# A change to a kernel

A Trainium2 kernel in Tile. Each change is traced through the code before it is run; then its result is given, and at the end why.

## The inputs

From the reference program:

~~~python
D_MODEL = 1024
BATCH = 1
SEQ = 1024
DEPTH = 1
CHUNK = 64
N_MEM = 256
GDN_HEAD_DIM = 128
GDN_WIDTH = D_MODEL
GDN_HEADS = GDN_WIDTH // GDN_HEAD_DIM
CONV_WIDTH = 4
GLA_HEADS = 4
GLA_KEY_WIDTH = D_MODEL // 2
GLA_VAL_WIDTH = D_MODEL
GLA_KEY_DIM = GLA_KEY_WIDTH // GLA_HEADS
GLA_VAL_DIM = GLA_VAL_WIDTH // GLA_HEADS
GLA_GATE_RANK = 16
GLA_GATE_TAU = 16.0
XATTN_HEADS = 4
XATTN_HEAD_DIM = D_MODEL // XATTN_HEADS
D_FF = 4 * D_MODEL
NORM_EPS = 1e-6
IN_SIZES = (GDN_WIDTH, GDN_WIDTH, GDN_WIDTH, GDN_WIDTH, GDN_HEADS, GDN_HEADS,
            GLA_KEY_WIDTH, GLA_KEY_WIDTH, GLA_VAL_WIDTH, GLA_VAL_WIDTH, GLA_GATE_RANK,
            D_MODEL, D_MODEL)
IN_WIDTH = 4 * GDN_WIDTH + 2 * GDN_HEADS + 2 * GLA_KEY_WIDTH + 2 * GLA_VAL_WIDTH + GLA_GATE_RANK + 2 * D_MODEL
kernel_name = "hybrid_gdn_gla_gated_merge_xattn_sqrelu"
_drawn_inputs = setup_inputs
def setup_inputs(seed: int = 0) -> dict:
    key = jax.random.key(seed)
    ks = iter(jax.random.split(key, 32))
    nrm = lambda shape, scale: jax.random.normal(next(ks), shape, jnp.float32) * scale
    gain = lambda n: 1.0 + nrm((DEPTH, n), 0.02)
    a_log = jnp.log(jax.random.uniform(next(ks), (DEPTH, GDN_HEADS), jnp.float32, 1.0, 16.0))
    dt = jnp.exp(jax.random.uniform(next(ks), (DEPTH, GDN_HEADS), jnp.float32, np.log(1e-3), np.log(1e-1)))
    dt_bias = dt + jnp.log(-jnp.expm1(-dt))
    return {
        "x": nrm((BATCH, SEQ, D_MODEL), 1.0),
        "mem": nrm((BATCH, N_MEM, D_MODEL), 1.0),
        "norm_mix_g": gain(D_MODEL),
        "w_in": nrm((DEPTH, D_MODEL, IN_WIDTH), D_MODEL ** -0.5),
        "gdn_conv_w": nrm((DEPTH, CONV_WIDTH, 3 * GDN_WIDTH), CONV_WIDTH ** -0.5),
        "gdn_a_log": a_log,
        "gdn_dt_bias": dt_bias,
        "gdn_norm_g": gain(GDN_HEAD_DIM),
        "gla_w_gate2": nrm((DEPTH, GLA_GATE_RANK, GLA_KEY_WIDTH), GLA_GATE_RANK ** -0.5),
        "gla_b_gate": nrm((DEPTH, GLA_KEY_WIDTH), 0.1),
        "gla_norm_g": gain(GLA_VAL_DIM),
        "w_branch_gdn": nrm((DEPTH, GDN_WIDTH, D_MODEL), GDN_WIDTH ** -0.5),
        "w_branch_gla": nrm((DEPTH, GLA_VAL_WIDTH, D_MODEL), GLA_VAL_WIDTH ** -0.5),
        "w_out": nrm((DEPTH, D_MODEL, D_MODEL), D_MODEL ** -0.5),
        "norm_xattn_g": gain(D_MODEL),
        "norm_mem_g": gain(D_MODEL),
        "xattn_wq": nrm((DEPTH, D_MODEL, D_MODEL), D_MODEL ** -0.5),
        "xattn_wk": nrm((DEPTH, D_MODEL, D_MODEL), D_MODEL ** -0.5),
        "xattn_wv": nrm((DEPTH, D_MODEL, D_MODEL), D_MODEL ** -0.5),
        "xattn_wo": nrm((DEPTH, D_MODEL, D_MODEL), D_MODEL ** -0.5),
        "norm_mlp_g": gain(D_MODEL),
        "mlp_w1": nrm((DEPTH, D_MODEL, D_FF), D_MODEL ** -0.5),
        "mlp_w2": nrm((DEPTH, D_FF, D_MODEL), D_FF ** -0.5),
        "norm_final_g": 1.0 + nrm((D_MODEL,), 0.02),
    }
def setup_inputs(seed=0):
    import zlib
    import numpy as np
    out = dict(_drawn_inputs(seed))
    spreads = {}
    factors = {'norm_mix_g': 3.325,
     'gdn_norm_g': 8.0,
     'gla_b_gate': 3.995,
     'gla_norm_g': 8.0,
     'norm_xattn_g': 8.0,
     'norm_mem_g': 8.0,
     'norm_mlp_g': 14.066,
     'norm_final_g': 8.426}
    for name, (base, spread) in spreads.items():
        noise = np.random.default_rng([zlib.crc32(name.encode()), seed]).standard_normal(out[name].shape)
        drawn = base * np.exp(spread * noise) if base else spread * noise
        out[name] = __import__('jax').numpy.asarray(drawn.astype(out[name].dtype))
    for name, factor in factors.items():
        out[name] = (out[name] * factor).astype(out[name].dtype)
    return out
~~~

## The kernel

This version passes the check below. Parts that the changes do not touch are left out, as marked.

~~~python
from collections import deque
from contextlib import ExitStack
import numpy as np
import concourse.bass as bass
import concourse.tile as tile
from concourse import mybir
from concourse.masks import make_identity
F32 = mybir.dt.float32
F32R = mybir.dt.float32r
AF = mybir.ActivationFunctionType
ALU = mybir.AluOpType
AX = mybir.AxisListType
MUL, ADD, SUB = ALU.mult, ALU.add, ALU.subtract
P = 128
D = 1024
T = 1024
NB = 8
MEM = 256
GH = 8
LH = 4
XH = 4
EPS = 1e-6
HALF = 512
NEG = -1.0e30
URGENT = 4000
NFILL = 5
EARLY = 2
def c3(t):
    return t.rearrange("p (c t) -> p c t", t=P)
def bcol(t, n):
    return t.rearrange("p (c t) -> p c t", t=1).broadcast_to([P, t.shape[1], n])
class Layer:
    def __init__(self, ctx, tc, a):
        self.ctx, self.tc, self.nc, self.a = ctx, tc, tc.nc, a
        self.n = 0
        self.dense = deque()
    def name(self, s):
        self.n += 1
        return f"{s}_{self.n}"
    def pool(self, ctx, name, side, bufs=1):
        return ctx.enter_context(self.tc.tile_pool(name=name, bufs=bufs, side=side, reuse_waits="tile"))
    def til(self, pool, shape, tag, dt=F32, bufs=None):
        kw = {} if bufs is None else {"bufs": bufs}
        return pool.tile(list(shape), dt, tag=tag, name=self.name(tag), **kw)
    def psd(self):
        return self.ps.tile([P, HALF], F32, tag="d", name=self.name("pd"), bufs=4)
    def pss(self):
        return self.ps.tile([P, HALF], F32, tag="s", name=self.name("ps"), bufs=4)
    def urgent(self):
        return self.tc.high_priority(offset=URGENT)
    def push(self, name, gen):
        self.dense.append((name, gen))
    def fill(self, n):
        while n > 0 and self.dense:
            try:
                next(self.dense[0][1])
                n -= 1
            except StopIteration:
                self.dense.popleft()
    def until(self, name):
        while any(k == name for k, _ in self.dense):
            self.fill(1)
    def drain(self):
        while self.dense:
            self.fill(1)
    def mm3(self, out, pairs):
        nc = self.nc
        n = len(pairs)
        for i, ((lh, ll), (rh, rl)) in enumerate(pairs):
            nc.tensor.matmul(out, lh, rh, start=(i == 0), stop=False)
            yield
            nc.tensor.matmul(out, lh, rl, start=False, stop=False)
            yield
            nc.tensor.matmul(out, ll, rh, start=False, stop=(i == n - 1))
            yield
    def all3(self, out, pairs):
        for _ in self.mm3(out, pairs):
            pass
    def pairs_fm(self, w, c0, act, half, m=P, ks=range(NB)):
        hi, lo = act[half]
        return [((w[0][:, k, c0:c0 + m], w[1][:, k, c0:c0 + m]), (hi[:, k, :], lo[:, k, :])) for k in ks]
    def pairs_tm(self, act, tb, w, ks=range(NB)):
        hi, lo = act[tb // 4]
        ts = slice((tb % 4) * P, (tb % 4 + 1) * P)
        return [((hi[:, k, ts], lo[:, k, ts]), (w[0][:, k, :], w[1][:, k, :])) for k in ks]
    def g_fm(self, getw, cols, act, evict, m=P, halves_first=False):
        w = getw()
        n = len(cols)
        for i in range(2 * n):
            j, half = (i % n, i // n) if halves_first else (i // 2, i % 2)
            pt = self.psd()
            yield from self.mm3(pt[:m], self.pairs_fm(w, cols[j], act, half, m))
            with self.urgent():
                evict(j, half, pt)
    def rsqrt(self, pool, v, n):
        nc = self.nc
        y = self.til(pool, [P, 8], "rs_y", bufs=2)[:, :n]
        t = self.til(pool, [P, 8], "rs_t", bufs=2)[:, :n]
        o = self.til(pool, [P, 8], "rs_o", bufs=3)[:, :n]
        nc.gpsimd.tensor_tensor(y, v, self.mhalf[:, :n], ALU.pow)
        nc.vector.tensor_tensor(t, y, y, MUL)
        nc.vector.tensor_tensor(t, t, v, MUL)
        nc.vector.tensor_scalar(t, t, -0.5, 1.5, MUL, ADD)
        nc.vector.tensor_tensor(o, y, t, MUL)
        return o
    def split(self, raw, hi, lo, lo_eng=None):
        nc = self.nc
        nc.scalar.activation(hi, raw, AF.Copy)
        (lo_eng or nc.gpsimd).tensor_tensor(lo, raw, hi.bitcast(F32), SUB)
    def wunit(self, wp, src, shape, lo_eng=None, bufs=2, raws=3):
        nc = self.nc
        with self.urgent():
            hi = self.til(wp, [P] + shape, "whi", F32R, bufs=bufs)
            lo = self.til(wp, [P] + shape, "wlo", F32R, bufs=bufs)
            st = shape[0] // 2
            for i in range(2):
                s = (slice(None), slice(i * st, (i + 1) * st))
                raw = self.til(wp, [P, st] + shape[1:], "raw", bufs=raws)
                nc.sync.dma_start(raw, src[s])
                self.split(raw, hi[s], lo[s], lo_eng)
        return hi, lo
    def transpose4(self, srcs):
        pt = self.pss()
        for i, s in enumerate(srcs):
            self.nc.tensor.transpose(pt[:, i * P:(i + 1) * P], s, self.ident)
        return pt
    def slot(self, name, shape=(2, NB, HALF), dt=F32R):
        pool = self.bp if name[0] == "A" else self.bp2
        return self.til(pool, (P,) + shape, name, dt, bufs=1)
    def act(self, name):
        t = self.slot(name)
        return t[:, 0], t[:, 1]
    def colsum(self, out, src, n):
        for i in range(n):
            self.nc.tensor.matmul(out[:, i:i + 1], src[:, i * P:(i + 1) * P], self.ones, start=True, stop=True)
    def rms_cols(self, pool, acc, n, scale=1.0 / D):
        pt = self.pss()
        self.colsum(pt, acc, n)
        v = self.til(pool, [P, 16], "n_v", bufs=2)[:, :n]
        self.nc.vector.tensor_scalar(v, pt[:, :n], scale, EPS, MUL, ADD)
        return self.rsqrt(pool, v, n)
    def rows_of(self, r, n):
        pt = self.pss()
        for i in range(n):
            self.nc.tensor.matmul(pt[:, i * P:(i + 1) * P], r[:, i:i + 1].broadcast_to([P, P]), self.ident,
                                  start=True, stop=True)
        return pt
    def sumsq_add(self, pool, acc, blk, src, eng, tag, bufs):
        nc = self.nc
        if blk == 0:
            nc.scalar.activation(acc, src, AF.Square)
            return
        q = self.til(pool, [P, HALF], tag, bufs=bufs)[:, :src.shape[1]]
        nc.scalar.activation(q, src, AF.Square)
        eng.tensor_tensor(acc, acc, q, ADD)
    def scaled_split(self, pool, src, g, rb, hi, lo, lo_eng, tag, bufs):
        q = self.til(pool, [P, HALF], tag, bufs=bufs)
        self.nc.vector.scalar_tensor_tensor(q, src, g, rb, MUL, MUL)
        self.split(q, hi, lo, lo_eng)
    def consts(self):
        nc, a = self.nc, self.a
        cp = self.cp = self.pool(self.ctx, "const", "left")
        self.ident = self.til(cp, [P, P], "ident")
        make_identity(self.tc.nc, self.ident)
        self.mhalf = self.til(cp, [P, 16], "mhalf")
        nc.vector.memset(self.mhalf, -0.5)
        self.ones = self.til(cp, [P, 1], "ones")
        nc.vector.memset(self.ones, 1.0)
        cols = self.til(cp, [P, 56], "cols")
        with self.urgent():
            nc.sync.dma_start(cols, a["cols"])
        self.g_mix, self.g_x = cols[:, 0:8], cols[:, 8:16]
        self.g_mem, self.g_mlp = cols[:, 16:24], cols[:, 24:32]
        self.b_gate, self.g_fin = cols[:, 32:36], cols[:, 48:56]
        self.a_log, self.dt_bias = cols[:, 39:40], cols[:, 40:41]
        gh = self.til(cp, [P, 3], "ghalf")
        nc.vector.tensor_scalar(gh, cols[:, 36:39], 0.5, None, MUL)
        self.g_gdn, self.g_gla = gh[:, 0:1], gh[:, 1:3]
        self.convw = self.til(cp, [P, 24, 4], "convw")
        nc.sync.dma_start(self.convw, a["convw"])
        self.tm = self.til(cp, [P, NB, 2, GH], "tm")
        self.geg = self.til(cp, [P, NB, GH], "geg")
        self.gneg = self.til(cp, [P, NB, GH], "gneg")
    def phase0(self, wp):
        nc, a = self.nc, self.a
        with ExitStack() as ctx:
            sp = self.pool(ctx, "p0", "right")
            mraw = self.til(sp, [P, NB, MEM], "mraw", bufs=1)
            mT = self.til(sp, [P, 2, NB, MEM], "mT", F32R, bufs=1)
            with self.urgent():
                for i in range(2):
                    nc.sync.dma_start(mraw[:, 4 * i:4 * i + 4], a["memT"][:, 4 * i:4 * i + 4])
                for k in range(NB):
                    g = self.g_mem[:, k:k + 1]
                    nc.scalar.activation(mT[:, 0, k], mraw[:, k], AF.Copy, scale=g)
                    nc.vector.scalar_tensor_tensor(mT[:, 1, k], mraw[:, k], g, mT[:, 0, k].bitcast(F32), MUL, SUB)
            xs = []
            def load_x(half):
                x = self.til(sp, [P, NB, HALF], "x", bufs=2)
                with self.urgent():
                    for k in range(0, NB, 2):
                        nc.sync.dma_start(x[:, k:k + 2], a["xT"][:, k:k + 2, half * HALF:(half + 1) * HALF])
                xs.append(x)
            def sums(src, w):
                acc = self.til(sp, [P, HALF], "acc", bufs=3)[:, :w]
                with self.urgent():
                    for k in range(NB):
                        self.sumsq_add(sp, acc, k, src[:, k], nc.vector, "sq", 2)
                return acc
            kv, rm = {}, []
            def project(which, u):
                if u == 0:
                    kv[which] = self.til(sp, [P, 2, NB, MEM], "kv", F32R, bufs=1)
                dst = kv[which]
                w = self.wunit(wp, a[which][u], [NB, 256], nc.vector)
                for j in range(2):
                    pt = self.psd()
                    js = slice(j * P, (j + 1) * P)
                    yield from self.mm3(pt[:, :MEM], [((w[0][:, k, js], w[1][:, k, js]),
                                                       (mT[:, 0, k], mT[:, 1, k])) for k in range(NB)])
                    o = u * 2 + j
                    with self.urgent():
                        nc.scalar.activation(dst[:, 0, o, :], pt[:, :MEM], AF.Copy)
                        nc.vector.tensor_tensor(dst[:, 1, o, :], pt[:, :MEM], dst[:, 0, o, :].bitcast(F32), SUB)
            def fold_q(h):
                kT = kv["wk"]
                w = self.wunit(wp, a["wqT"][h], [2, 1024], nc.vector)
                for fb in range(0, NB, 2):
                    pt = self.psd()
                    for j in range(2):
                        fs = slice((fb + j) * P, (fb + j + 1) * P)
                        yield from self.mm3(pt[:, j * MEM:(j + 1) * MEM],
                                            [((w[0][:, k, fs], w[1][:, k, fs]),
                                              (kT[:, 0, 2 * h + k, :], kT[:, 1, 2 * h + k, :])) for k in range(2)])
                    with self.urgent():
                        st = self.til(sp, [P, 2, MEM], "gst", bufs=3)
                        for j in range(2):
                            nc.vector.tensor_tensor(st[:, j, :], pt[:, j * MEM:(j + 1) * MEM], rm[1], MUL)
                        nc.sync.dma_start(self.Gd[h][:, fb:fb + 2, :], st)
            def fold_o(h):
                vT = kv["wv"]
                w = self.wunit(wp, a["wo"][h], [2, 1024])
                for mb in range(2):
                    ms = slice(mb * P, (mb + 1) * P)
                    for half in range(2):
                        pt = self.psd()
                        s = slice(half * HALF, (half + 1) * HALF)
                        yield from self.mm3(pt, [((vT[:, 0, 2 * h + k, ms], vT[:, 1, 2 * h + k, ms]),
                                                  (w[0][:, k, s], w[1][:, k, s])) for k in range(2)])
                        with self.urgent():
                            st = self.til(sp, [P, 2, MEM], "gst", bufs=3)
                            nc.scalar.activation(st.rearrange("p a b -> p (a b)"), pt, AF.Copy, scale=rm[0][:, mb:mb + 1])
                            for j in range(2):
                                nc.sync.dma_start(self.Ud[half * 2 + j][:, 2 * h + mb, :], st[:, j, :])
            def x_norm(half, acc):
                r = self.rms_cols(sp, acc, 4)
                self.fill(16)
                rb = self.rows_of(r, 4)
                hi, lo = self.hT[half]
                for k in range(NB):
                    with self.urgent():
                        self.scaled_split(sp, xs[half][:, k], self.g_mix[:, k:k + 1], rb, hi[:, k], lo[:, k],
                                          nc.gpsimd if k % 2 else nc.vector, "sx", 4)
            for u in range(4):
                self.push(f"K{u}", project("wk", u))
                if u == 1:
                    self.push_gate(wp, sp, 0, 2, "gst", 3, 3)
            for h in range(XH):
                self.push(f"Q{h}", fold_q(h))
            for u in range(4):
                self.push(f"V{u}", project("wv", u))
                self.push(f"O{u}", fold_o(u))
                if u == 1:
                    self.push_gate(wp, sp, 2, 2, "gst", 3, 3)
            self.fill(1)
            load_x(0)
            acc = [sums(xs[0], HALF)]
            self.until("K0")
            self.fill(1)
            load_x(1)
            self.fill(11)
            x_norm(0, acc[0])
            acc.append(sums(xs[1], HALF))
            macc = sums(mraw, MEM)
            self.until("K1")
            self.fill(8)
            x_norm(1, acc[1])
            self.until("g0")
            rm.append(self.rms_cols(sp, macc, 2))
            self.until("K2")
            pt = self.rows_of(rm[0], 2)
            rm.append(self.til(sp, [P, MEM], "rmb", bufs=1))
            nc.scalar.activation(rm[1], pt[:, :MEM], AF.Copy)
            self.drain()
    def log1p(self, e, w):
        nc = self.nc
        nc.scalar.activation(w, e, AF.Copy, bias=1.0)
        nc.vector.scalar_tensor_tensor(e, w, 1.0, e, SUB, SUB)
        nc.scalar.activation(w, w, AF.Ln)
        nc.vector.tensor_tensor(w, w, e, SUB)
    def g_small(self, wp, sp):
        nc = self.nc
        sm = self.sm = self.til(sp, [96, T], "sm", bufs=1)
        def evict(j, half, pt):
            nc.scalar.activation(sm[:, half * HALF:(half + 1) * HALF], pt[:96], AF.Copy)
        return self.g_fm(lambda: self.wunit(wp, self.a["w_small"], [NB, 96]), [0], self.hT, evict, m=96)
    def decay_rows(self, sp):
        nc, sm = self.nc, self.sm
        y = self.til(sp, [P, T], "g1")[:8]
        e = self.til(sp, [P, T], "g1")[:8]
        l = self.til(sp, [P, T], "g1")[:8]
        nc.scalar.activation(y, sm[0:8], AF.Identity, bias=self.dt_bias[:8])
        nc.scalar.activation(e, y, AF.Abs)
        nc.scalar.activation(e, e, AF.Exp, scale=-1.0)
        self.log1p(e, l)
        nc.vector.scalar_tensor_tensor(l, y, 0.0, l, ALU.max, ADD)
        na = self.til(sp, [P, 1], "na", bufs=1)[:8]
        nc.scalar.activation(na, self.a_log[:8], AF.Exp)
        nc.vector.tensor_scalar(l, l, na, -1.0, MUL, MUL)
        gb = self.til(sp, [P, T], "g1")[:64]
        nc.gpsimd.memset(gb, 0.0)
        nc.vector.tensor_tensor_scan(gb[0:8], self.mask[:8], l, 0.0, MUL, ADD)
        nc.sync.dma_start(self.gcd, gb[0:8])
        nc.scalar.activation(gb[32:40], sm[32:40], AF.Tanh, scale=0.5)
        nc.vector.tensor_scalar(gb[32:40], gb[32:40], 0.5, 0.5, MUL, ADD)
        return gb
    def decay_cols(self, gb):
        nc = self.nc
        pt = self.pss()
        for c in range(NB):
            nc.tensor.transpose(pt[:, c * 64:(c + 1) * 64], gb[:, c * P:(c + 1) * P], self.ident[:64, :64])
        nc.vector.tensor_copy(self.tm, pt.rearrange("p (a b c) -> p a b c", b=2, c=32)[:, :, :, 0:GH])
        nc.scalar.activation(self.geg, self.tm[:, :, 0], AF.Exp)
        nc.vector.tensor_scalar(self.gneg, self.geg, -1.0, None, MUL)
    def push_gla_qk(self, wp, sp, h):
        nc = self.nc
        qk = [self.til(sp, [P, T], "qk", bufs=3) for _ in range(2)]
        def evict(j, half, pt):
            nc.scalar.activation(qk[j][:, half * HALF:(half + 1) * HALF], pt, AF.Copy,
                                 scale=(float(P) ** -0.5, 1.0)[j])
        self.push(f"qk{h}", self.g_fm(lambda: self.wunit(wp, self.a["w_gla"][3 * h], [NB, 256]),
                                      [0, P], self.hT, evict))
        return qk
    def push_gla_v(self, wp, sp, h):
        nc = self.nc
        v = self.til(sp, [P, NB, 256], "v", bufs=1)
        def gen():
            w = self.wunit(wp, self.a["w_gla"][3 * h + 1], [NB, 256])
            for g in range(4):
                pt = self.psd()
                for j in range(2):
                    yield from self.mm3(pt[:, j * 256:(j + 1) * 256], self.pairs_tm(self.hT, g * 2 + j, w))
                with self.urgent():
                    nc.scalar.activation(v[:, g * 2:g * 2 + 2, :], pt.rearrange("p (a b) -> p a b", a=2), AF.Copy)
        self.push(f"v{h}", gen())
        return v
    def push_gla_r(self, wp, sp, h):
        nc = self.nc
        sr = self.til(sp, [P, 2, T], "sr", bufs=1)
        def evict(j, half, pt):
            s = slice(half * HALF, (half + 1) * HALF)
            th = self.til(sp, [P, HALF], "th", bufs=1)
            nc.scalar.activation(th, pt, AF.Tanh, scale=0.5)
            nc.vector.scalar_tensor_tensor(sr[:, j, s], th, 1.0, pt, ADD, MUL)
        self.push(f"r{h}", self.g_fm(lambda: self.wunit(wp, self.a["w_gla"][3 * h + 2], [NB, 256]),
                                     [0, P], self.hT, evict))
        return sr
    def gla_gate(self, sp, h):
        nc = self.nc
        zb = self.til(sp, [P, T], "g1")
        for half in range(2):
            s = slice(half * HALF, (half + 1) * HALF)
            pt = self.pss()
            nc.tensor.matmul(pt, self.w2g[:, h * P:(h + 1) * P], self.sm[:, s], start=True, stop=True)
            nc.scalar.activation(zb[:, s], pt, AF.Identity, bias=self.b_gate[:, h:h + 1])
        e = self.til(sp, [P, T], "g1")
        l = self.til(sp, [P, T], "g1")
        nc.scalar.activation(e, zb, AF.Abs)
        nc.scalar.activation(e, e, AF.Exp, scale=-1.0)
        self.log1p(e, l)
        nc.vector.scalar_tensor_tensor(l, zb, 0.0, l, ALU.min, SUB)
        bc = self.til(sp, [P, T], "bc", bufs=1)
        nc.vector.tensor_tensor_scan(bc, self.mask, l, 0.0, MUL, ADD)
        return bc
    def gla_prep(self, sp, qk, bc):
        nc = self.nc
        sc = 1.0 / 16.0
        qT, kT = qk
        c64 = lambda t: t.rearrange("p (c t) -> p c t", t=64)
        ext = lambda: self.til(sp, [P, T], "ex", bufs=4)
        qd, kd, xc = ext(), ext(), ext()
        nc.vector.tensor_tensor(c64(qd), c64(bc), c64(bc)[:, :, 32:33].broadcast_to([P, 16, 64]), SUB)
        nc.scalar.activation(kd, qd, AF.Exp, scale=-sc)
        nc.scalar.activation(qd, qd, AF.Exp, scale=sc)
        nc.vector.tensor_tensor(qd, qT, qd, MUL)
        nc.vector.tensor_tensor(kd, kT, kd, MUL)
        ref = c3(bc)[:, :, 63:64].broadcast_to([P, NB, 64])
        nc.vector.tensor_tensor(c3(xc)[:, :, 0:64], ref, c3(bc)[:, :, 0:64], SUB)
        nc.vector.tensor_tensor(c3(xc)[:, :, 64:128], c3(bc)[:, :, 64:128], ref, SUB)
        nc.scalar.activation(xc, xc, AF.Exp, scale=sc)
        nc.vector.tensor_tensor(c3(xc)[:, :, 0:64], c3(kT)[:, :, 0:64], c3(xc)[:, :, 0:64], MUL)
        nc.vector.tensor_tensor(c3(xc)[:, :, 64:128], c3(qT)[:, :, 64:128], c3(xc)[:, :, 64:128], MUL)
        ek = ext()
        nc.vector.tensor_tensor(c3(ek), c3(bc)[:, :, 127:128].broadcast_to([P, NB, P]), c3(bc), SUB)
        nc.scalar.activation(ek, ek, AF.Exp, scale=sc)
        nc.vector.tensor_tensor(kT, kT, ek, MUL)
        eb = ext()
        nc.scalar.activation(eb, bc, AF.Exp, scale=sc)
        nc.vector.tensor_tensor(qT, qT, eb, MUL)
        ge = self.til(sp, [P, NB], "ge", bufs=2)
        nc.vector.tensor_copy(ge, c3(eb)[:, :, 127])
        return qd, kd, xc, ge
    def gla_scores(self, sp, qd, kd, xc, kdec):
        nc = self.nc
        AT = self.til(sp, [P, NB, P], "AT", bufs=1)
        nc.gpsimd.memset(AT[64:128, :, 0:64], 0.0)
        for g in range(2):
            pt = self.pss()
            p3 = c3(pt)
            for j in range(4):
                o = (g * 4 + j) * P
                nc.tensor.matmul(p3[0:64, j, 0:64], kd[:, o:o + 64], qd[:, o:o + 64], start=True, stop=True)
                nc.tensor.matmul(p3[0:64, j, 64:128], xc[:, o:o + 64], xc[:, o + 64:o + 128], start=True, stop=True)
                nc.tensor.matmul(p3[64:128, j, 64:128], kd[:, o + 64:o + 128], qd[:, o + 64:o + 128],
                                 start=True, stop=True)
            gs = slice(g * 4, g * 4 + 4)
            nc.scalar.activation(AT[0:64, gs, :], p3[0:64], AF.Copy)
            nc.scalar.activation(AT[64:128, gs, 64:128], p3[64:128, :, 64:128], AF.Copy)
            nc.gpsimd.affine_select(AT[:, gs, :], AT[:, gs, :], pattern=[[0, 4], [1, P]],
                                    compare_op=ALU.is_ge, fill=0.0, base=0, channel_multiplier=-1)
        kdt = self.til(sp, [P, NB, P], "kdt", bufs=1)
        for g in range(2):
            pt = self.transpose4([kdec[:, (g * 4 + j) * P:(g * 4 + j + 1) * P] for j in range(4)])
            nc.scalar.activation(kdt[:, g * 4:g * 4 + 4, :], c3(pt), AF.Copy)
        return AT, kdt
    def gla_scan(self, sp, AT, kdt, qdec, v, ge, nfill):
        nc = self.nc
        ss = self.til(sp, [P, NB], "ss", bufs=2)
        o = self.til(sp, [P, NB, 256], "o", bufs=1)
        S = None
        for c in range(NB):
            if c < NB - 1:
                pk = self.pss()
                nc.tensor.matmul(pk[:, :256], kdt[:, c, :], v[:, c, :], start=True, stop=True)
            po = self.pss()
            nc.tensor.matmul(po[:, :256], AT[:, c, :], v[:, c, :], start=True, stop=(c == 0))
            if c > 0:
                nc.tensor.matmul(po[:, :256], qdec[:, c * P:(c + 1) * P], S, start=False, stop=True)
            if c < NB - 1:
                S2 = self.til(sp, [P, 256], "S", bufs=2)
                if c == 0:
                    nc.vector.tensor_copy(S2, pk[:, :256])
                else:
                    nc.vector.scalar_tensor_tensor(S2, S, ge[:, c:c + 1], pk[:, :256], MUL, ADD)
                S = S2
            nc.vector.tensor_copy(o[:, c, :], po[:, :256])
            jk = self.til(sp, [P, 256], "jk", bufs=1)
            nc.scalar.activation(jk, o[:, c, :], AF.Square, scale=1.0 / 16.0, accum_out=ss[:, c:c + 1])
            self.fill(nfill)
        vv = self.til(sp, [P, NB], "vv", bufs=2)
        nc.vector.tensor_scalar(vv, ss, 1.0, EPS, MUL, ADD)
        f = self.rsqrt(sp, vv, NB)
        for g in range(2):
            gs = slice(g * 4, g * 4 + 4)
            nc.vector.tensor_tensor(o[:, gs], o[:, gs], bcol(f[:, gs], 256), MUL)
        return o
    def gla_out(self, sp, h, o, sr):
        nc = self.nc
        for j in range(2):
            oT = self.til(sp, [P, T], "ex", bufs=4)
            for g in range(2):
                s = slice(g * HALF, (g + 1) * HALF)
                pt = self.transpose4([o[:, g * 4 + i, j * P:(j + 1) * P] for i in range(4)])
                nc.vector.scalar_tensor_tensor(oT[:, s], pt, self.g_gla[:, j:j + 1], sr[:, j, s], MUL, MUL)
            nc.sync.dma_start(self.obd[2 * h + j], oT)
    def phase_gla(self, wp):
        nc = self.nc
        with ExitStack() as ctx:
            sp = self.pool(ctx, "pgla", "right", bufs=3)
            self.w2g = self.til(sp, [96, 512], "w2g", bufs=1)
            nc.sync.dma_start(self.w2g, self.a["w2g"])
            self.mask = self.til(sp, [P, T], "mask", bufs=1)
            nc.gpsimd.memset(self.mask, 1.0)
            nc.gpsimd.memset(self.mask[:, 0:T:P], 0.0)
            self.push("small", self.g_small(wp, sp))
            qk = self.push_gla_qk(wp, sp, 0)
            self.until("small")
            self.fill(24)
            bc = self.gla_gate(sp, 0)
            gb = self.decay_rows(sp)
            self.until("qk0")
            for h in range(LH):
                prep = self.gla_prep(sp, qk, bc)
                v = self.push_gla_v(wp, sp, h)
                sr = self.push_gla_r(wp, sp, h)
                self.until(f"v{h}")
                if h == 0:
                    self.decay_cols(gb)
                self.fill(24)
                AT, kdt = self.gla_scores(sp, *prep[:3], qk[1])
                qdec, ge = qk[0], prep[3]
                self.until(f"r{h}")
                if h < LH - 1:
                    qk = self.push_gla_qk(wp, sp, h + 1)
# ... lines 505 to 507 left out
                if h < LH - 1:
                    self.until(f"qk{h + 1}")
                    bc = self.gla_gate(sp, h + 1)
                self.drain()
# ... lines 512 to 553 left out
    def sumsq(self, sp, pt, ss):
        for i in range(4):
            jk = self.til(sp, [P, P], "jk", bufs=1)
            self.nc.scalar.activation(jk, pt[:, i * P:(i + 1) * P], AF.Square, accum_out=ss[:, i:i + 1])
    def gdn_keys(self, sp, sq, h, st):
# ... lines 559 to 577 left out
        NT = st["NT"] = self.til(sp, [P, NB, P], "NT", bufs=2)
# ... lines 579 to 587 left out
    def gdn_queries(self, sp, sq, st):
        nc = self.nc
        k, q, dm = st["k"], st["q"], st["dm"]
        AT = st["AT"] = self.til(sq, [P, NB, P], "AT", bufs=2)
# ... lines 592 to 604 left out
    def gdn_subst(self, sp, sq, sts):
        nc = self.nc
        C = self.til(sq, [P, 32, 32], "X", bufs=2)
# ... lines 608 to 616 left out
        X = self.til(sq, [P, 32, 32], "X", bufs=2)
# ... lines 618 to 631 left out
        PT, PF = self.subPT, self.til(sp, [P, 16, P], "PF", bufs=1)
# ... lines 633 to 638 left out
    def gdn_inverse(self, sts, PF, nfill):
        nc = self.nc
        PT = self.subPT
# ... lines 642 to 648 left out
        for k in range(3):
            n, s = 96 - 32 * k, slice(32 + 32 * k, P)
            for NT, u, v in groups:
                pt = self.pss()
                for i in range(4):
                    Z = PT[:, v + i, s] if k == 0 else NT[:, u + i, s]
# ... lines 655 to 662 left out
    def gdn_v(self, sp, st):
        nc = self.nc
        v = st["v"] = self.til(sp, [P, NB, P], "v", bufs=2)
        for g in range(2):
            pt = self.transpose4([st["vT"][:, 4 * g + i, :] for i in range(4)])
            gs = slice(4 * g, 4 * g + 4)
            nc.vector.tensor_tensor(v[:, gs, :], c3(pt), bcol(st["vs"][:, gs], P), MUL)
# ... lines 670 to 718 left out
    def push_gdn_z(self, wp, sp, sq, h, st):
        nc = self.nc
        def evict(j, half, pt):
            if half == 0:
                st["sz"] = self.til(sq, [P, 32, 32], "X", bufs=2).rearrange("p a b -> p (a b)")
            s = slice(half * HALF, (half + 1) * HALF)
            th = self.til(sq, [P, HALF], "tg", bufs=3)
            nc.scalar.activation(th, pt, AF.Tanh, scale=0.5)
            nc.vector.scalar_tensor_tensor(st["sz"][:, s], th, 1.0, pt, ADD, MUL)
        self.push(f"z{h}", self.g_fm(lambda: self.wunit(wp, self.a["w_gdn"][4 * h + 3], [NB, P], raws=2),
                                     [0], self.hT, evict))
    def gdn_norm(self, sp, st):
        nc = self.nc
        v = st["v"]
        vv = self.til(sp, [P, NB], "vv", bufs=2)
        nc.vector.scalar_tensor_tensor(vv, st["ss"], 1.0 / P, st["eq"], MUL, ADD)
        f = self.rsqrt(sp, vv, NB)
        nc.vector.tensor_tensor(v, v, bcol(f, P), MUL)
    def gdn_out(self, h, st):
        nc = self.nc
        for g in range(2):
            s = slice(g * HALF, (g + 1) * HALF)
            pt = self.transpose4([st["v"][:, g * 4 + i, :] for i in range(4)])
            nc.vector.scalar_tensor_tensor(st["sz"][:, s], pt, self.g_gdn, st["sz"][:, s], MUL, MUL)
        nc.sync.dma_start(self.oad[h], st["sz"])
    def push_gate(self, wp, sp, i, n=1, tag="tg", tbufs=3, raws=2):
        nc, a = self.nc, self.a
        src = a["w_gate2"][i // 2] if n == 2 else a["w_gate"][i - 2 * EARLY]
        def evict(j, half, pt):
            t = self.til(sp, [P, HALF], tag, bufs=tbufs)
            nc.scalar.activation(t, pt, AF.Tanh, scale=0.5)
            nc.sync.dma_start(self.tgd[i + j][:, half * HALF:(half + 1) * HALF], t)
        self.push(f"g{i}", self.g_fm(lambda: self.wunit(wp, src, [NB, n * P], raws=raws), [j * P for j in range(n)],
                                     self.hT, evict, halves_first=n == 2))
    def phase_gdn(self, wp):
        nc, a = self.nc, self.a
        with ExitStack() as ctx:
# ... lines 756 to 761 left out
            def push_keys(hs):
                sts = [{}, {}]
                for h, st in zip(hs, sts):
                    st["k"] = self.til(sp, [P, NB, P], "k", bufs=4)
                    self.push_conv(wp, sp, sq, f"k{h}", GH + h, a["w_gdn"][4 * h], lambda acc, st=st: st["k"])
                return sts
# ... lines 768 to 772 left out
            for p in range(GH // 2):
# ... lines 774 to 778 left out
                    def out(acc, st=st):
                        st["vT"] = c3(acc)
                        return st["vT"]
                    self.push_conv(wp, sp, sq, f"v{h}", 2 * GH + h, a["w_gdn"][4 * h + 2], out)
                self.push_gdn_z(wp, sp, sq, hs[0], sts[0])
                self.push_gate(wp, sq, next(gates))
                self.push_gdn_z(wp, sp, sq, hs[1], sts[1])
                nxt = None
                if p < GH // 2 - 1:
                    nxt = push_keys((2 * p + 2, 2 * p + 3))
                self.push_gate(wp, sq, next(gates))
                self.until(f"k{hs[1]}")
                self.fill(8)
                if last:
# ... lines 793 to 801 left out
                PF = self.gdn_subst(sp, sq, sts)
                self.until(f"v{hs[0]}")
                self.gdn_queries(sp, sq, sts[0])
                self.fill(24)
                self.gdn_queries(sp, sq, sts[1])
                self.until(f"z{hs[0]}")
                self.gdn_v(sq, sts[0])
                self.fill(24)
# ... lines 810 to 816 left out
                last, sts = list(zip(hs, sts)), nxt
            self.push_gate(wp, sq, next(gates))
            self.fill(12)
            for h, st in last:
# ... lines 821 to 825 left out
    def load_T(self, pool, src, dst, ks=range(NB)):
        nc = self.nc
        for k in ks:
            for half in range(2):
                raw = self.til(pool, [P, HALF], "q", bufs=4)
                nc.sync.dma_start(raw, src[k][:, half * HALF:(half + 1) * HALF])
                self.split(raw, dst[half][0][:, k, :], dst[half][1][:, k, :], nc.vector)
# ... lines 833 to 846 left out
    def phase_merge(self, sp, obT):
        nc, a = self.nc, self.a
        oaT = [self.act("A0"), self.act("A1")]
        def load(src, tag, bufs):
            t = self.til(sp, [P, HALF], tag, bufs=bufs)
            nc.sync.dma_start(t, src)
            return t
        def hs(half):
            return slice(half * HALF, (half + 1) * HALF)
        def g_yb(u):
            w = self.wslot(a["w_bgla"][u], [NB, 256])
            for j in range(2):
                blk = 2 * u + j
                for half in range(2):
                    tb = load(self.tgd[8 + blk][:, hs(half)], "acc", 2)
                    pt = self.psd()
                    yield from self.mm3(pt, self.pairs_fm(w, j * P, obT, half))
                    with self.urgent():
                        nc.vector.scalar_tensor_tensor(tb, tb, 1.0, pt, ADD, MUL)
                        nc.sync.dma_start(self.m1d[blk][:, hs(half)], tb)
# ... lines 867 to 887 left out
        for u in range(3):
            self.until(f"yb{u}")
            self.load_T(sp, self.oad, oaT, range(3 * u, min(3 * u + 3, NB)))
        self.drain()
# ... lines 892 to 894 left out
        def gen(half, u):
            if half == 0 or u == 0:
                ws[u] = self.wslot(src[u], [NB, 256])
            for j in range(2):
                pt = self.psd()
                yield from self.mm3(pt, self.pairs_fm(ws[u], j * P, act, half))
                with self.urgent():
                    evict(2 * u + j, half, pt)
# ... lines 903 to 909 left out
        for half in range(2):
# ... lines 911 to 914 left out
        self.acc = [self.til(sp, [P, HALF], "acc", bufs=2) for _ in range(2)]
        def evict(blk, half, pt):
            if half not in h2:
                h2[half] = self.act(("A1", "B0")[half])
            xb = x1[:, blk, half * HALF:(half + 1) * HALF]
            hi, lo = h2[half]
            g = self.g_x[:, blk:blk + 1]
            nc.vector.scalar_tensor_tensor(xb, pt, 0.5, xb, MUL, ADD)
            nc.scalar.activation(hi[:, blk], xb, AF.Copy, scale=g)
            nc.vector.scalar_tensor_tensor(lo[:, blk], xb, g, hi[:, blk].bitcast(F32), MUL, SUB)
            self.sumsq_add(sp, self.acc[half], blk if half == 0 else (blk + 2) % NB, xb, nc.gpsimd, "q", 4)
        self.push_halves(a["w_out"], mT, evict)
        self.drain()
    def phase_attn(self, sp):
# ... lines 929 to 932 left out
        def scales(half):
            r = self.rms_cols(sp, self.acc[half], 4)
            rs[half] = self.til(sp, [P, 2, 4], "rsc", bufs=2)
            for i, f in enumerate((sc, -sc)):
                nc.vector.tensor_scalar(rs[half][:, i], r, f, None, MUL)
        def flush():
            h, g, ps = pend.pop()
            if g not in pT:
                pT[g] = self.act(("B1", "A1")[g])
            for mb in range(2):
                pt = self.transpose4([e[:, mb * P:(mb + 1) * P] for e in ps])
                k = 2 * h + mb
                nc.scalar.activation(pT[g][0][:, k, :], pt, AF.Copy)
                nc.vector.tensor_tensor(pT[g][1][:, k, :], pt, pT[g][0][:, k, :].bitcast(F32), SUB)
# ... lines 947 to 971 left out
        scales(0)
        self.until("S00")
        scales(1)
        self.drain()
        x2 = self.xT
        self.acc = [self.til(sp, [P, HALF], "acc", bufs=2) for _ in range(2)]
        def evict(blk, half, pt):
            xb = x2[:, blk, half * HALF:(half + 1) * HALF]
            nc.vector.tensor_tensor(xb, pt, xb, ADD)
            self.sumsq_add(sp, self.acc[half], blk if half == 0 else (blk + 2) % NB, xb, nc.gpsimd, "q", 4)
        self.push_halves(self.Ud, [pT[0], pT[1]], evict)
        self.fill(60)
        flush()
        self.until("H03")
        self.fill(24)
        self.h3 = {}
        self.norm_mlp(sp, 0, 24)
        self.drain()
    def norm_mlp(self, sp, half, n):
        nc = self.nc
        r = self.rms_cols(sp, self.acc[half], 4)
        self.fill(n)
        rb = self.rows_of(r, 4)
        hi, lo = self.h3[half] = self.act(("B0", "B1")[half])
        for k in range(NB):
            self.scaled_split(sp, self.xT[:, k, half * HALF:(half + 1) * HALF], self.g_mlp[:, k:k + 1], rb,
                              hi[:, k], lo[:, k], nc.gpsimd if k % 2 else nc.vector, "q", 4)
    def phase_mlp(self, sp):
# ... lines 1000 to 1018 left out
        def down(u, s, acc=None):
# ... lines 1020 to 1051 left out
        for i, s in enumerate(parts):
            accs.append(self.til(sp, [P, HALF], "acc", bufs=2)[:, :s.stop - s.start])
            self.push(f"f{i}", down(15, s, accs[i]))
            self.until(f"f{i - 1}")
            if i:
                self.fill(18)
# ... lines 1058 to 1079 left out
    def run(self):
        tc = self.tc
        self.ps = self.ctx.enter_context(tc.tile_pool(name="ps", bufs=4, space=bass.MemoryType.PSUM))
        dp = self.ctx.enter_context(tc.tile_pool(name="dram", bufs=1, space=bass.MemoryType.DRAM))
        dt = lambda shape, n: dp.tile(list(shape), F32, tag=n, name=n)
# ... lines 1085 to 1117 left out
def _units(w, cols, n):
    w = w[:, cols]
    width = w.shape[1] // n
    return np.ascontiguousarray(w.reshape(8, P, n, width).transpose(2, 1, 0, 3))
def _rows(w, n):
    r, c = w.shape
    return np.ascontiguousarray(w.reshape(n, r // n // P, P, c).transpose(0, 2, 1, 3))
def _layout(i):
# ... lines 1126 to 1130 left out
    A = {}
# ... lines 1132 to 1175 left out
def kernel(**inputs):
# ... lines 1177 to 1180 left out
    for name, v in _layout(inputs).items():
        arrays[f"in_{name}_dram"] = v
        a[name] = nc.dram_tensor(f"in_{name}_dram", v.shape, mybir.dt.from_np(v.dtype), kind="ExternalInput").ap()
    a["out"] = nc.dram_tensor("out_0_dram", (D, T), F32, kind="ExternalOutput").ap()
# ... lines 1185 to 1190 left out
~~~

## The check

Each version is built for the chip and then run in the instruction-level simulator with its race detector on. The run must end, and the outputs must be finite and agree with the reference within bounds. A version can fail by a data race, a semaphore race, a deadlock, NaN or inf, wrong values, a read of memory that it has not written, or a refusal by the build. The simulator fills memory that was never written with NaN and refuses most reads of bytes that still belong to an earlier tile. Tile gives a tile its slot at its first write; tiles of one tag take their slots in the order in which the code first writes them, while other ready work may be reordered; a deadlock over slots is found when the kernel is built.

## Change 1, to the kernel above

~~~diff
--- before.py
+++ after.py
@@ -252,9 +252,9 @@
                             nc.scalar.activation(st.rearrange("p a b -> p (a b)"), pt, AF.Copy, scale=rm[0][:, mb:mb + 1])
                             for j in range(2):
                                 nc.sync.dma_start(self.Ud[half * 2 + j][:, 2 * h + mb, :], st[:, j, :])
-            def x_norm(half, acc):
+            def x_norm(half, acc, n):
                 r = self.rms_cols(sp, acc, 4)
-                self.fill(16)
+                self.fill(n)
                 rb = self.rows_of(r, 4)
                 hi, lo = self.hT[half]
                 for k in range(NB):
@@ -263,7 +263,7 @@
                                           nc.gpsimd if k % 2 else nc.vector, "sx", 4)
             for u in range(4):
                 self.push(f"K{u}", project("wk", u))
-                if u == 1:
+                if u == 0:
                     self.push_gate(wp, sp, 0, 2, "gst", 3, 3)
             for h in range(XH):
                 self.push(f"Q{h}", fold_q(h))
@@ -276,15 +276,13 @@
             load_x(0)
             acc = [sums(xs[0], HALF)]
             self.until("K0")
+            x_norm(0, acc[0], 0)
             self.fill(1)
             load_x(1)
-            self.fill(11)
-            x_norm(0, acc[0])
             acc.append(sums(xs[1], HALF))
             macc = sums(mraw, MEM)
-            self.until("K1")
-            self.fill(8)
-            x_norm(1, acc[1])
+            self.fill(31)
+            x_norm(1, acc[1], 16)
             self.until("g0")
             rm.append(self.rms_cols(sp, macc, 2))
             self.until("K2")
~~~

### Trace

1. Hunks in order.
 - `x_norm(half, acc, n)` takes a count, and `self.fill(n)` replaces `self.fill(16)` between `rms_cols` and `rows_of`.
 - `if u == 1` becomes `if u == 0`: the two-block gate g0 is queued right after K0. It uses tags `whi`/`wlo`/`raw`/`gst`, PSUM tag `d`, `self.hT` and `tgd[0..1]`.
 - `x_norm(0, acc[0], 0)` moves up directly behind `until("K0")`; `fill(1)` and `load_x(1)` follow it; `fill(11)` goes. Tags touched include `x`, `acc`, `sx`, `rs_*`, `n_v` and PSUM tag `s`; `x_norm` writes `self.hT[0]`.
 - `until("K1")` and `fill(8)` become `fill(31)`; the second norm is `x_norm(1, acc[1], 16)`.

2. The signature. `x_norm` is called twice and both calls pass three arguments. With n = 0, `fill(0)` fails its condition `n > 0` and emits nothing, so `rows_of(r, 4)` follows `rms_cols` directly. `r` is written by `rsqrt` before `rows_of` reads it, and Tile puts in the waits. This closes.

3. The queue order. The push loop now gives K0, g0, K1, K2, K3, Q0..Q3, V0, O0, and so on. `push_gate` with n = 2 takes `a["w_gate2"][0]`, shape argument [8, 256], raws 3, as before. The `w` unit has the same shape as that of `project`, and the `raws=3` count matches the default, so the `raw` tag keeps one slot count. `gst` keeps bufs 3 with tiles [P, 512] or [P, 2, 256], 2 KiB either way. No space grows.

4. What g0 reads. `g_fm(..., self.hT, evict, halves_first=True)` runs i = 0..3 with `j, half = (i % n, i // n)`: (0,0), (1,0), (0,1), (1,1). Each i is 8 pairs times 3 matmuls, so 24 yields. Yields 1 to 48 read `hT[0]`; yields 49 to 96 read `hT[1]`. The first matmul is `matmul(out, lh, rh, start=True)` with `rh = hi[:, 0, :]` of `hT[0]`.

5. Who writes `hT`. The printed writers are the `scaled_split` calls in `x_norm`, through `self.split(q, hi, lo, lo_eng)` into `hi[:, k], lo[:, k]`. `consts` does not touch them. The line that creates `self.hT` is in the part of `run` left out; no printed line fills it before `phase0`. The question is therefore whether any g0 step is emitted before `x_norm(0)`.

6. Running the queue by hand up to K0's end. K0 has j = 0, 1, each with 8 pairs of 3 matmuls, hence 48 yields. The opening `self.fill(1)` takes yield 1. `until("K0")` loops `self.fill(1)` while K0 is in the deque. Its first 47 trips take yields 2 to 48. K0 is then suspended at its 48th yield and is still in the deque, because `popleft` happens only on `StopIteration`.

7. Trip 48 of `until("K0")`. `fill(1)` enters with n = 1 and calls `next` on K0. K0 emits its last evict and ends, so `StopIteration` is raised. The handler is `self.dense.popleft()` alone; `n -= 1` was skipped. The loop `while n > 0 and self.dense` goes on with n = 1, and the head is now g0. `next` on g0 runs `getw()`, which emits the whole `wunit`, then `self.psd()`, then `pairs_fm`, then the first matmul, and yields. Only then is n 0. So `until(name)` always emits one step of the following entry.

8. Test against the earlier code. There the entry after K0 was K1, which reads only `mT` and its own weights, both already written. The overshoot into g0 came at `until("K1")`, after `x_norm(0, acc[0])`. The old order kept the extra step harmless; the new order makes it g0's first matmul.

9. Consequence in program order. The matmul reading `hT[0]` hi, block 0, is written in the code before `x_norm(0, acc[0], 0)` writes those bytes. Tile derives dependencies from access order, so the later write waits on this read rather than the read on the write. The read has no producer. Its 128 x 512 operand is memory never written under that tile. If it went through as NaN, the start matmul would put NaN in the accumulation group for `tgd[0]`, half 0; the read itself comes first.

10. The second norm, with the same count. After `until("K0")` g0 stands at 1. `fill(1)` gives 2, `fill(31)` gives 33. Inside `x_norm(1, acc[1], 16)`, `fill(16)` gives 49. By step 4, yield 49 is the first matmul of (0, half 1), which reads `hT[1]` hi, block 0. It comes before the `scaled_split` loop of half 1. Without the extra step of step 7 the total would be 48 and would stop exactly at the end of half 0. A second unwritten read therefore exists, certain on every schedule.

11. Does an ordering rule rescue either read? Reordering across engines cannot place the split before this matmul once the write depends on the read. Nothing closes the suspicion.

12. Slots and remaining places. `load_x(1)` takes the second of two `x` slots. `sums(mraw, MEM)` takes the third `acc` of 3. `until("g0")` overshoots into K1, which reads `mT` and is safe. `until("K2")` overshoots into K3, also safe; `rm[1]` is appended before `drain` reaches Q0's evict. `rm[0]` is appended before V and O. Weights take `whi` in queue order, two slots, each freed when its generator's matmuls end. No cycle shows there.

13. Weighing. Two certain faults of one kind: g0's yield 1 before the first norm, and its yield 49 before the second. The first is met first. A slot is given at first write, and this read precedes any write, so the builder might also object or stall over it; that behaviour is not shown. The forecast is a read of never-written memory, at the first matmul of g0 on `hT[0]`.

Verdict before the run: it reads memory that it has not written, or goes out of bounds (chance of passing: 4 in 100).

### Result

The version read memory that it had not written, or went out of bounds.

~~~text
RuntimeError: Attempt to read data for sbuf tensor A0_10_133 (id: 15) accessed memory that's uninitialized
~~~

## Trying a fix

Steps 7 and 10 found it. `A0_10` is the tenth named tile, after nine in `consts`, so likely `hT[0]`; 133 and id 15 are the tool's. `until("K0")` must give way to exactly 47 fills, which also puts yield 49 after the second norm.

~~~diff
--- before.py
+++ after.py
@@ -276,5 +276,5 @@
             load_x(0)
             acc = [sums(xs[0], HALF)]
-            self.until("K0")
+            self.fill(47)
             x_norm(0, acc[0], 0)
             self.fill(1)
~~~

With 1 + 47 fills K0 stands at its 48th yield, and g0 is untouched before the first norm. The next `fill(1)` ends K0 and emits g0's yield 1; 31 and 16 more reach 48, so `hT[1]` stays unread until its split. K0's last evict moves behind the norm, holding one of four `d` slots, with the norm on tag `s`. A hidden slot or queue cycle is the small remaining risk. Chance of passing: 91 in 100.

The patched version passed the check.

The run confirms that the patched order passes the check; it was not run on a chip. The patch cures the fault and keeps the new order; what it gives up is that K0's last evict and the loading of g0's weights are now emitted after the first norm. "must give way to exactly 47 fills" is false: 46 also keep g0 short of both unwritten halves; 47 is the largest safe count there. That `A0_10` is `hT[0]` rests on left-out lines. `until` itself could be mended too, as it still steps past its entry.

## Why change 1 failed

The deciding rule comes from `fill`: `fill(1)` takes one yield as long as the queue has one left, from the next entry if the head ends. Before the change K1 stood behind K0, so the extra step read only `mT` and weights, and g0 stood at 25 of its 48 half 0 yields when half 1 was split.

A chip would be harmed (not run): Tile tracks the later write as following the read, so the matmul consumes whatever bytes SBUF holds and spoils the gate stored in `tgd`.

The trace in hindsight. The forecast was right, and for the real cause. Step 7 decided it, though its "always" is too strong: `until` emits no further step when the named entry is the last in the queue, as at `until(f"r{h}")` in `phase_gla`, or has already left it. For K0 the recount agrees: K0 has 2 × 8 × 3 = 48 yields, and g0 stands at 1, 2, 33 and 49 after `until`, `fill(1)`, `fill(31)` and `fill(16)`.

The second fault, of step 10, was never reported, since the run stopped at an earlier read. The patched version lacks it: 0 + 1 + 31 + 16 = 48, the end of half 0.

The doubt in step 13, that the builder might object or stall, is settled: the error is a refused read of uninitialized memory. Steps 5 and 9 rest on the creation of `hT` in left-out lines of `run`.

To carry over. When generator queue entries are reordered, a fill count is changed or a producer call is moved, count the steps each entry has emitted at every producer call, including one that `until` takes past its named entry, and check that every operand those steps read is written earlier in the code.
